# LayerNorm running totals moved from SBUF into two PSUM banks of aux (first and second norms)

A Trainium2 kernel in raw Bass, reviewed for correctness before it was run.

## The reference

~~~python
import math
import jax, jax.numpy as jnp
from jax import lax
import numpy as np
D_MODEL = 1024
BATCH = 1
SEQ = 1024
DEPTH = 1
MEM_LEN = 256
SB_HEADS = 8
SB_HEAD_DIM = D_MODEL // 16
SB_WIDTH = SB_HEADS * SB_HEAD_DIM
SB_BLOCK = 128
RET_HEADS = 4
RET_QK_DIM = D_MODEL // 8
RET_V_DIM = 2 * RET_QK_DIM
RET_QK_WIDTH = RET_HEADS * RET_QK_DIM
RET_V_WIDTH = RET_HEADS * RET_V_DIM
RET_CHUNK = 128
ROPE_BASE = 10000.0
N_BRANCHES = 2
OFF_SB_Q = 0
OFF_SB_K = OFF_SB_Q + SB_WIDTH
OFF_SB_V = OFF_SB_K + SB_WIDTH
OFF_RET_Q = OFF_SB_V + SB_WIDTH
OFF_RET_K = OFF_RET_Q + RET_QK_WIDTH
OFF_RET_V = OFF_RET_K + RET_QK_WIDTH
OFF_RET_G = OFF_RET_V + RET_V_WIDTH
OFF_GATE = OFF_RET_G + RET_V_WIDTH
IN_WIDTH = OFF_GATE + N_BRANCHES * D_MODEL
MEM_HEADS = 4
MEM_HEAD_DIM = D_MODEL // MEM_HEADS
FFN_HIDDEN = -(-8 * D_MODEL // (3 * 256)) * 256
DN_ALPHA = (2.0 * DEPTH) ** 0.25
DN_BETA = (8.0 * DEPTH) ** -0.25
LN_EPS = 1e-5
kernel_name = "hybrid_stickbreak_retention_deepnorm"
def layer_norm(x, g, b):
    xf = x.astype(jnp.float32)
    mu = jnp.mean(xf, -1, keepdims=True)
    var = jnp.mean(jnp.square(xf - mu), -1, keepdims=True)
    return ((xf - mu) * lax.rsqrt(var + LN_EPS)).astype(x.dtype) * g + b
def head_norm(x):
    xf = x.astype(jnp.float32)
    mu = jnp.mean(xf, -1, keepdims=True)
    var = jnp.mean(jnp.square(xf - mu), -1, keepdims=True)
    return (xf - mu) * lax.rsqrt(var + LN_EPS)
def rotary(x):
    S, d = x.shape[1], x.shape[-1]
    half = d // 2
    inv = 1.0 / (ROPE_BASE ** (jnp.arange(half, dtype=jnp.float32) / half))
    ang = jnp.arange(S, dtype=jnp.float32)[:, None] * inv[None, :]
    cos = jnp.cos(ang)[None, :, None, :]
    sin = jnp.sin(ang)[None, :, None, :]
    xf = x.astype(jnp.float32)
    x1, x2 = xf[..., :half], xf[..., half:]
    return jnp.concatenate([x1 * cos - x2 * sin, x1 * sin + x2 * cos], -1).astype(x.dtype)
def stick_breaking_attention(q, k, v):
    B, S, H, d = q.shape
    nb = S // SB_BLOCK
    qb = (q.astype(jnp.float32) * (d ** -0.5)).reshape(B, nb, SB_BLOCK, H, d).transpose(1, 0, 3, 2, 4)
    kf = k.astype(jnp.float32).transpose(0, 2, 1, 3)
    vf = v.astype(jnp.float32).transpose(0, 2, 1, 3)
    key_pos = jnp.arange(S)
    def one_block(args):
        q_blk, blk = args
        q_pos = blk * SB_BLOCK + jnp.arange(SB_BLOCK)
        mask = key_pos[None, :] < q_pos[:, None]
        z = jnp.einsum('bhqd,bhkd->bhqk', q_blk, kf)
        log_beta = jax.nn.log_sigmoid(z)
        log_rem = jnp.where(mask, jax.nn.log_sigmoid(-z), 0.0)
        later = lax.cumsum(log_rem, axis=3, reverse=True) - log_rem
        w = jnp.where(mask, jnp.exp(log_beta + later), 0.0)
        return jnp.einsum('bhqk,bhkd->bhqd', w, vf)
    out = lax.map(one_block, (qb, jnp.arange(nb)))
    return out.transpose(1, 0, 3, 2, 4).reshape(B, S, H * d)
def retention(q, k, v):
    B, S, H, dk = q.shape
    dv = v.shape[-1]
    nc = S // RET_CHUNK
    log_gamma = jnp.log1p(-jnp.exp2(-5.0 - jnp.arange(H, dtype=jnp.float32)))
    qc = (q.astype(jnp.float32) * (dk ** -0.5)).reshape(B, nc, RET_CHUNK, H, dk)
    kc = k.astype(jnp.float32).reshape(B, nc, RET_CHUNK, H, dk)
    vc = v.astype(jnp.float32).reshape(B, nc, RET_CHUNK, H, dv)
    idx = jnp.arange(RET_CHUNK, dtype=jnp.float32)
    rel = idx[:, None] - idx[None, :]
    decay = jnp.where(rel[None] >= 0,
                      jnp.exp(log_gamma[:, None, None] * jnp.maximum(rel, 0.0)[None]), 0.0)
    scores = jnp.einsum('bnihd,bnjhd->bnhij', qc, kc) * decay
    inner = jnp.einsum('bnhij,bnjhe->bnihe', scores, vc)
    k_decay = jnp.exp(log_gamma[None, :] * (RET_CHUNK - 1.0 - idx)[:, None])
    chunk_kv = jnp.einsum('bnjhd,jh,bnjhe->nbhde', kc, k_decay, vc)
    chunk_decay = jnp.exp(log_gamma * RET_CHUNK)[None, :, None, None]
    def step(state, kv):
        return state * chunk_decay + kv, state
    _, states = lax.scan(step, jnp.zeros((B, H, dk, dv), jnp.float32), chunk_kv)
    q_decay = jnp.exp(log_gamma[None, :] * (idx + 1.0)[:, None])
    cross = jnp.einsum('bnihd,ih,nbhde->bnihe', qc, q_decay, states)
    return (inner + cross).reshape(B, S, H, dv)
def memory_cross_attention(x, mem, w_q, w_kv, w_o):
    B, S, _ = x.shape
    q = (x @ w_q).reshape(B, S, MEM_HEADS, MEM_HEAD_DIM)
    kv = (mem @ w_kv).reshape(B, MEM_LEN, 2, MEM_HEADS, MEM_HEAD_DIM)
    k, v = kv[:, :, 0], kv[:, :, 1]
    s = jnp.einsum('bshd,bmhd->bhsm', q.astype(jnp.float32), k.astype(jnp.float32)) * (MEM_HEAD_DIM ** -0.5)
    p = jax.nn.softmax(s, axis=-1)
    o = jnp.einsum('bhsm,bmhd->bshd', p, v.astype(jnp.float32)).reshape(B, S, D_MODEL)
    return o.astype(x.dtype) @ w_o
def setup_inputs(seed: int = 0) -> dict:
    key = jax.random.key(seed)
    ks = jax.random.split(key, 24)
    nrm = lambda k, shape: jax.random.normal(k, shape, jnp.float32)
    def dense(k, fan_in, fan_out, scale=1.0):
        return nrm(k, (DEPTH, fan_in, fan_out)) * (fan_in ** -0.5) * scale
    gain = lambda k: 1.0 + 0.02 * nrm(k, (DEPTH, D_MODEL))
    bias = lambda k, n: 0.02 * nrm(k, (DEPTH, n))
    col_scale = jnp.concatenate([
        jnp.ones((OFF_SB_V,), jnp.float32),
        jnp.full((SB_WIDTH,), DN_BETA, jnp.float32),
        jnp.ones((2 * RET_QK_WIDTH,), jnp.float32),
        jnp.full((RET_V_WIDTH,), DN_BETA, jnp.float32),
        jnp.ones((RET_V_WIDTH + N_BRANCHES * D_MODEL,), jnp.float32)])
    mem_kv_scale = jnp.concatenate([jnp.ones((D_MODEL,), jnp.float32),
                                    jnp.full((D_MODEL,), DN_BETA, jnp.float32)])
    return {
        "x": nrm(ks[0], (BATCH, SEQ, D_MODEL)),
        "mem": nrm(ks[1], (BATCH, MEM_LEN, D_MODEL)),
        "w_in": dense(ks[2], D_MODEL, IN_WIDTH) * col_scale,
        "b_gate": bias(ks[3], N_BRANCHES * D_MODEL),
        "w_sb_o": dense(ks[4], SB_WIDTH, D_MODEL),
        "w_ret_o": dense(ks[5], RET_V_WIDTH, D_MODEL),
        "w_mix_o": dense(ks[6], D_MODEL, D_MODEL, DN_BETA),
        "ln1_g": gain(ks[7]),
        "ln1_b": bias(ks[8], D_MODEL),
        "w_mem_q": dense(ks[9], D_MODEL, D_MODEL),
        "w_mem_kv": dense(ks[10], D_MODEL, 2 * D_MODEL) * mem_kv_scale,
        "w_mem_o": dense(ks[11], D_MODEL, D_MODEL, DN_BETA),
        "ln2_g": gain(ks[12]),
        "ln2_b": bias(ks[13], D_MODEL),
        "w_ffn_in": dense(ks[14], D_MODEL, 2 * FFN_HIDDEN, DN_BETA),
        "w_ffn_out": dense(ks[15], FFN_HIDDEN, D_MODEL, DN_BETA),
        "ln3_g": gain(ks[16]),
        "ln3_b": bias(ks[17], D_MODEL),
    }
def reference(x, mem, w_in, b_gate, w_sb_o, w_ret_o, w_mix_o, ln1_g, ln1_b,
              w_mem_q, w_mem_kv, w_mem_o, ln2_g, ln2_b, w_ffn_in, w_ffn_out, ln3_g, ln3_b):
    B, S, _ = x.shape
    for l in range(DEPTH):
        h = x @ w_in[l]
        sb_q = h[..., OFF_SB_Q:OFF_SB_K].reshape(B, S, SB_HEADS, SB_HEAD_DIM)
        sb_k = h[..., OFF_SB_K:OFF_SB_V].reshape(B, S, SB_HEADS, SB_HEAD_DIM)
        sb_v = h[..., OFF_SB_V:OFF_RET_Q].reshape(B, S, SB_HEADS, SB_HEAD_DIM)
        r_q = rotary(h[..., OFF_RET_Q:OFF_RET_K].reshape(B, S, RET_HEADS, RET_QK_DIM))
        r_k = rotary(h[..., OFF_RET_K:OFF_RET_V].reshape(B, S, RET_HEADS, RET_QK_DIM))
        r_v = h[..., OFF_RET_V:OFF_RET_G].reshape(B, S, RET_HEADS, RET_V_DIM)
        r_g = h[..., OFF_RET_G:OFF_GATE]
        gates = jax.nn.sigmoid(h[..., OFF_GATE:] + b_gate[l]).reshape(B, S, N_BRANCHES, D_MODEL)
        y_sb = stick_breaking_attention(sb_q, sb_k, sb_v).astype(x.dtype) @ w_sb_o[l]
        ret = head_norm(retention(r_q, r_k, r_v)).reshape(B, S, RET_V_WIDTH)
        y_ret = (jax.nn.silu(r_g) * ret.astype(x.dtype)) @ w_ret_o[l]
        mix = (gates[:, :, 0] * y_sb + gates[:, :, 1] * y_ret) @ w_mix_o[l]
        x = layer_norm(DN_ALPHA * x + mix, ln1_g[l], ln1_b[l])
        xa = memory_cross_attention(x, mem, w_mem_q[l], w_mem_kv[l], w_mem_o[l])
        x = layer_norm(DN_ALPHA * x + xa, ln2_g[l], ln2_b[l])
        f = x @ w_ffn_in[l]
        ff = (jax.nn.silu(f[..., :FFN_HIDDEN]) * f[..., FFN_HIDDEN:]) @ w_ffn_out[l]
        x = layer_norm(DN_ALPHA * x + ff, ln3_g[l], ln3_b[l])
    return x
_drawn_inputs = setup_inputs
def setup_inputs(seed=0):
    import zlib
    import numpy as np
    out = dict(_drawn_inputs(seed))
    spreads = {}
    factors = {'b_gate': 38.346,
     'ln1_g': 7.769,
     'ln1_b': 8.092,
     'ln2_g': 7.929,
     'ln2_b': 7.542,
     'ln3_g': 8.162,
     'ln3_b': 8.212}
    for name, (base, spread) in spreads.items():
        noise = np.random.default_rng([zlib.crc32(name.encode()), seed]).standard_normal(out[name].shape)
        drawn = base * np.exp(spread * noise) if base else spread * noise
        out[name] = __import__('jax').numpy.asarray(drawn.astype(out[name].dtype))
    for name, factor in factors.items():
        out[name] = (out[name] * factor).astype(out[name].dtype)
    return out
~~~

## The kernel before

This version passed the check below.

Parts that the change does not touch are left out, as marked.

~~~python
from contextlib import ExitStack
import numpy as np
import concourse.bass as bass
from concourse import mybir
ALU = mybir.AluOpType
ACT = mybir.ActivationFunctionType
F32 = mybir.dt.float32
F32R = mybir.dt.float32r
AX_X = mybir.AxisListType.X
P = 128
D = 1024
SEQ = 1024
HALF = 512
KT = D // P
MEM = 256
SB_HEADS, SB_DIM = 8, 64
SB_PAIRS = SB_HEADS // 2
SB_WIDTH = SB_HEADS * SB_DIM
RET_HEADS, RET_QK, RET_V = 4, 128, 256
RET_WIDTH = RET_HEADS * RET_V
MEM_HEADS, MEM_DIM = 4, 256
FFN = 2816
FFN_TILES = FFN // P
ALPHA = 2.0 ** 0.25
EPS = 1e-5
QT = SEQ // P
MASKED = -1e30
BLK_SB_Q, BLK_SB_K, BLK_SB_V = 0, 4, 8
BLK_RET_Q, BLK_RET_K, BLK_RET_V, BLK_RET_G = 12, 16, 20, 28
BLK_GATE_SB, BLK_GATE_RET = 36, 44
CH_RET, CH_GRET, CH_SB, CH_GSB, CH_MIX, CH_MEM, CH_MO, CH_FFN = 0, 24, 40, 55, 64, 80, 104, 120
SRC_MIX, SRC_MEM, SRC_MO, SRC_FFN = 64, 72, 96, 104
U_RET, U_GRET, U_SB, U_GSB, U_MIX, U_MEM, U_MO, U_FFN = 0, 40, 56, 60, 74, 90, 114, 130
RU, XU = 10, 6
QUART = KT // 2
A11, A12, S2, S1, S3, A22, S4, A21 = range(8)
PLAIN_FORMS = (A11, A21, A12, A22)
PLAIN = 2
FORM_LIST = [(p, i) for p in range(PLAIN) for i in PLAIN_FORMS] + [
    (p, i) for p in range(PLAIN, FFN_TILES) for i in range(7)]
FORMS = len(FORM_LIST)
FORM_AT = {form: f for f, form in enumerate(FORM_LIST)}
PLAIN_PRODUCTS = 8 * PLAIN
PRODUCTS = PLAIN_PRODUCTS + 7 * (FFN_TILES - PLAIN)
SUMS = (S1, S2, S3, S4)
RING = 4
ADDS = KT - 1
TILES_BESIDE = {9: (0,), 10: (1, 2), 11: (3, 4), 12: (5, 6), 13: (7,)}
TURN_ORDER = (2, 3, 0, 1)
QUARTER = 256
SLOTS, TURNS = 6, 3
FIRST_OUTS = 6
LAST_TILES = [range(k, min(k + 4, FFN_TILES)) for k in range(0, FFN_TILES, 4)]
ITEMS = 2 * FFN_TILES + len(LAST_TILES)
SECTIONS = ((0, 512), (512, 256), (768, 256))
TAIL_DVE = 5
TAIL_ORDER = (0, 1, 5, 2, 6, 3, 7, 4)
STEPS = SB_PAIRS * QT
EARLY = 3
# ... lines 60 to 63 left out
def layer_program(nc, xT, memT, stream8, params, rope, consts, ret_branch, mid_x, hidden_store, outT):
    ctx = ExitStack()
    with ctx:
        def sem(name):
            return ctx.enter_context(nc.semaphore(name))
        def sb(stack, name, shape, dt=F32):
            return stack.enter_context(nc.sbuf_tensor(name, shape, dt))
# ... lines 71 to 89 left out
        with ExitStack() as st:
            y_acc = sb(st, "y_acc", [P, KT, HALF])
            y_total, y_total_sq, y_mean2, y_rstd = (
                sb(st, n, [P, HALF]) for n in ("y_total", "y_total_sq", "y_mean2", "y_rstd"))
        acc = sb(ctx, "acc", [P, KT, SEQ])
        w_raw = sb(ctx, "w_raw", [P, 2, D])
        w_hi = [sb(ctx, f"w_hi{s}", [P, D], F32R) for s in range(2)]
# ... lines 97 to 113 left out
            rp_hi, rp_lo = sb(st, "rp_hi", [P, 2, HALF], F32R), sb(st, "rp_lo", [P, 2, HALF], F32R)
            ret_out = sb(st, "ret_out", [P, 2, HALF])
            rt_sum, rt_sq = sb(st, "rt_sum", [P, HALF]), sb(st, "rt_sq", [P, HALF])
            rt_sum_hi, rt_sum_lo, rt_sq_hi, rt_sq_lo = (
                sb(st, n, [P, HALF], F32R) for n in ("rt_sum_hi", "rt_sum_lo", "rt_sq_hi", "rt_sq_lo"))
            r_mean2, r_rstd = sb(st, "r_mean2", [P, HALF]), sb(st, "r_rstd", [P, HALF])
            silu_g = sb(st, "silu_g", [P, 2, SEQ])
            diag = sb(st, "diag", [P, P])
            ret_ones = sb(st, "ret_ones", [P, P], F32R)
        with ExitStack() as st:
            ret_hi, ret_lo = sb(st, "ret_hi", [P, KT, SEQ], F32R), sb(st, "ret_lo", [P, KT, SEQ], F32R)
            gate_ret = sb(st, "gate_ret", [P, 2, SEQ])
        with ExitStack() as st:
            sb_out = sb(st, "sb_out", [P, 4, SEQ])
            with ExitStack() as s2:
                stick_set(s2, 0)
                stick = sb(s2, "stick", [P, 2, SEQ + 1])
                wT_hi, wT_lo = sb(s2, "wT_hi", [P, 2, SEQ], F32R), sb(s2, "wT_lo", [P, 2, SEQ], F32R)
                vT = sb(s2, "vT", [P, SEQ])
            for pieces in (sq_hi, sq_lo, sk_hi, sk_lo, sv_hi, sv_lo, beta):
                pieces.reverse()
            gate_sb = sb(st, "gate_sb", [P, EARLY, SEQ])
            with ExitStack() as s2:
                sb(s2, "gap1", [P, SEQ])
                sbo_hi, sbo_lo = sb(s2, "sbo_hi", [P, 4, SEQ], F32R), sb(s2, "sbo_lo", [P, 4, SEQ], F32R)
                gate_late = sb(s2, "gate_late", [P, KT - EARLY, SEQ])
        with ExitStack() as st:
            a_hi, a_lo = [], []
            for hf in range(2):
                a_hi.append(sb(st, f"a_hi{hf}", [P, KT, HALF], F32R))
                a_lo.append(sb(st, f"a_lo{hf}", [P, KT, HALF], F32R))
            square = sb(st, "square", [P, 2, HALF])
            total, total_sq = sb(st, "total", [P, HALF]), sb(st, "total_sq", [P, HALF])
            total_hi, total_lo, total_sq_hi, total_sq_lo = (
                sb(st, n, [P, HALF], F32R) for n in ("total_hi", "total_lo", "total_sq_hi", "total_sq_lo"))
            ln_mean2, ln_rstd = sb(st, "ln_mean2", [P, HALF]), sb(st, "ln_rstd", [P, HALF])
        with ExitStack() as st:
            t_hi, t_lo = {}, {}
            for j in (2, 3):
                t_hi[j], t_lo[j] = (sb(st, f"t{j}_{n}", [P, QUART, HALF], F32R) for n in ("hi", "lo"))
            with ExitStack() as s2:
                sums_c = sb(s2, "sums_c", [P, HALF])
            with ExitStack() as s2:
                sb(s2, "gap2", [P, HALF])
                early_hi, early_lo = sb(s2, "early_hi", [P, 4, HALF], F32R), sb(s2, "early_lo", [P, 4, HALF], F32R)
            h_raw = sb(st, "h_raw", [P, TURNS, HALF])
            with ExitStack() as s2:
                y_sq, y_t = sb(s2, "y_sq", [P, 4, HALF]), sb(s2, "y_t", [P, 2, HALF])
            h_hi, h_lo = sb(st, "h_hi", [P, TURNS, HALF], F32R), sb(st, "h_lo", [P, TURNS, HALF], F32R)
            w_next = sb(st, "w_next", [P, 2, D])
            sums_a = sb(st, "sums_a", [P, 3, HALF])
            with ExitStack() as s2:
                b12_hi, b12_lo = sb(s2, "b12_hi", [P, QUART, HALF], F32R), sb(s2, "b12_lo", [P, QUART, HALF], F32R)
            t_hi[4] = sb(st, "t4_hi", [P, QUART, HALF], F32R)
            t_lo[4] = sb(st, "t4_lo", [P, QUART, HALF], F32R)
            sums_b = sb(st, "sums_b", [P, 2, HALF])
        with ExitStack() as st:
            w_turns = sb(st, "w_turns", [P, 2, 2, D], F32R)
            far2_hi, far2_lo = sb(st, "far2_hi", [P, 4, HALF], F32R), sb(st, "far2_lo", [P, 4, HALF], F32R)
            sb(st, "gap3", [P, 13, HALF])
            far3_hi, far3_lo = sb(st, "far3_hi", [P, 2, HALF], F32R), sb(st, "far3_lo", [P, 2, HALF], F32R)
            w_sixth = sb(st, "w_sixth", [P, 2, D], F32R)
            y_total_hi, y_total_lo, y_total_sq_hi, y_total_sq_lo = (
                sb(st, n, [P, HALF], F32R) for n in ("y_total_hi", "y_total_lo", "y_total_sq_hi", "y_total_sq_lo"))
        with ExitStack() as st:
            ln_t = sb(st, "ln_t", [P, 4, HALF])
            mem_raw = sb(st, "mem_raw", [P, KT, MEM])
            mem_hi, mem_lo = sb(st, "mem_hi", [P, KT, MEM], F32R), sb(st, "mem_lo", [P, KT, MEM], F32R)
            mk_hi, mk_lo = sb(st, "mk_hi", [P, 2, MEM], F32R), sb(st, "mk_lo", [P, 2, MEM], F32R)
            mv_T = sb(st, "mv_T", [P, 2, MEM])
            mv_hi, mv_lo = sb(st, "mv_hi", [P, 2, MEM_DIM], F32R), sb(st, "mv_lo", [P, 2, MEM_DIM], F32R)
            with ExitStack() as s2:
                mq_hi, mq_lo = sb(s2, "mq_hi", [P, 2, SEQ], F32R), sb(s2, "mq_lo", [P, 2, SEQ], F32R)
                prob = [sb(s2, f"prob{hf}", [P, 4, MEM]) for hf in range(2)]
                pT_hi = [sb(s2, f"pT_hi{hf}", [P, 2, HALF], F32R) for hf in range(2)]
                pT_lo = [sb(s2, f"pT_lo{hf}", [P, 2, HALF], F32R) for hf in range(2)]
                neg_max, row_sum, inv_sum = ([sb(s2, f"{n}{hf}", [P, 4]) for hf in range(2)]
                                             for n in ("neg_max", "row_sum", "inv_sum"))
        unit = ctx.enter_context(nc.psum_tensor("unit", [P, 2, SEQ], F32))
        aux = ctx.enter_context(nc.psum_tensor("aux", [P, 4, HALF], F32))
        w_loaded = [sem(f"w_loaded{s}") for s in range(2)]
        w_hi_done, w_split, chunk_started = sem("w_hi_done"), sem("w_split"), sem("chunk_started")
        one_ready = sem("one_ready")
        consts_loaded, consts_ready = sem("consts_loaded"), sem("consts_ready")
        x_loaded = [sem(f"x_loaded{k}") for k in range(KT)]
        x_hi_done, x_split = sem("x_hi_done"), sem("x_split")
        unit_ready = sem("unit_ready")
        unit_drained = [sem(f"unit_drained{s}") for s in range(2)]
        rope_loaded, rope_products, rotated, rot_hi, rot_split = (
            sem(n) for n in ("rope_loaded", "rope_products", "rotated", "rot_hi", "rot_split"))
        rv_hi_done = sem("rv_hi_done")
        rz_ready, rp_hi_done, diag_masked, diag_hi, diag_lo, rp_split = (
            sem(n) for n in ("rz_ready", "rp_hi_done", "diag_masked", "diag_hi", "diag_lo", "rp_split"))
        ret_copied, rt_added, rt_hi, rt_split, norm_ready = (
            sem(n) for n in ("ret_copied", "rt_added", "rt_hi", "rt_split", "norm_ready"))
        r_mean_sq, r_var, r_std, r_rstd_ready, ret_centered, ret_normed, ret_gated = (
            sem(n) for n in ("r_mean_sq", "r_var", "r_std", "r_rstd_ready", "ret_centered", "ret_normed", "ret_gated"))
        ret_hi_done, ret_split = sem("ret_hi_done"), sem("ret_split")
        stick_edge, fill_ready, fill_drained = sem("stick_edge"), sem("fill_ready"), sem("fill_drained")
        qk_hi, fill_hi, v_turned, sv_hi_done, sv_split, z_ready, z_masked, z_read, stick_scanned = (
            sem(n) for n in ("qk_hi", "fill_hi", "v_turned", "sv_hi_done", "sv_split", "z_ready", "z_masked", "z_read",
                             "stick_scanned"))
        acc_saved, acc_back = sem("acc_saved"), sem("acc_back")
        w_ready, wt_ready, wt_hi, wt_split, sbo_ready, sbo_stored = (
            sem(n) for n in ("w_ready", "wt_ready", "wt_hi", "wt_split", "sbo_ready", "sbo_stored"))
        sbo_hi_done, sbo_split, branch_summed = sem("sbo_hi_done"), sem("sbo_split"), sem("branch_summed")
        mem_loaded, mem_hi_done, mem_split = sem("mem_loaded"), sem("mem_hi_done"), sem("mem_split")
        mkq_hi, s_ready, max_ready, neg_ready, exp_done, inv_ready, prob_ready = (
            sem(n) for n in ("mkq_hi", "s_ready", "max_ready", "neg_ready", "exp_done", "inv_ready", "prob_ready"))
        turn_ready, turn_hi, turn_split = sem("turn_ready"), sem("turn_hi"), sem("turn_split")
        t_ready, t_hi_done, t_split_pool, t_split_dve, form_summed = (
            sem(n) for n in ("t_ready", "t_hi_done", "t_split_pool", "t_split_dve", "form_summed"))
        p1_held, u2_held, p5_held, u3_held, c11_done, c22_done, c21_done, c12_done = (
# ... lines 227 to 235 left out
        class Norm:
            def __init__(self, tag):
                (self.summed, self.squared, self.total_added, self.square_added, self.total_ready, self.total_hi,
                 self.total_split, self.sums_taken, self.mean_sq, self.var, self.std, self.inverted, self.centered,
                 self.scaled, self.a_hi, self.a_split, self.affine, self.hi, self.done) = (
                    sem(f"{tag}_{n}") for n in (
                        "summed", "squared", "total_added", "square_added", "total_ready", "total_hi",
                        "total_split", "sums_taken", "mean_sq", "var", "std", "inverted", "centered",
                        "scaled", "a_hi", "a_split", "affine", "hi", "done"))
# ... lines 245 to 249 left out
        def turn_slot(n, j):
            if j == 3:
                return acc[:, QUART + TURN_ORDER[n], half(0)]
            m = (3 * n + j) % 6
            return sums_c[:] if m == 5 else sum_slot(m)
# ... lines 255 to 322 left out
        def _(sp):
# ... lines 324 to 367 left out
            for q in range(2 * KT):
# ... lines 369 to 372 left out
                sp.wait_ge(n2.affine, q + 1)
                sp.dma_start(mid_x[k][:, half(hf)], acc[:, k, half(hf)]).then_inc(mid_stored[hf], 16)
            for p in range(FFN_TILES):
                sp.wait_ge(w_split, CH_FFN + FORM_AT[p, S4 if p >= PLAIN else A22] + 1)
# ... lines 377 to 406 left out
        def _(pool):
# ... lines 408 to 435 left out
            def normed_part_lo(q):
                hf, k = divmod(q, KT)
                hi, lo = normed_x(hf, k)
                pool.wait_ge(n2.hi, q + 1)
                pool.tensor_tensor(lo, acc[:, k, half(hf)], f32(hi), ALU.subtract).then_inc(n2.done, 1)
            def turn_lo(n):
                k = TURN_ORDER[n]
# ... lines 443 to 515 left out
        def _(pe):
# ... lines 517 to 753 left out
            def sums(m, hf):
                pe.wait_ge(m.total_split, hf + 1)
                for b, (hi, lo) in enumerate(((total_hi, total_lo), (total_sq_hi, total_sq_lo))):
                    pe.matmul(aux[:, 2 * b + hf, :], ln_ones[:], lo[:], start=True, stop=False, skip_group_check=True)
                    x = pe.matmul(aux[:, 2 * b + hf, :], ln_ones[:], hi[:], start=False, stop=True, skip_group_check=True)
# ... lines 759 to 984 left out
        def _(act):
            for k in range(KT):
                act.dma_start(acc[:, k, :], xT[k * P:(k + 1) * P, :]).then_inc(x_loaded[k], 16)
            for k in range(KT):
                act.wait_ge(x_loaded[k], 16)
                act.activation(x_hi[:, k, :], acc[:, k, :], ACT.Copy).then_inc(x_hi_done, 1)
            with act.Fori(0, RET_HEADS) as h:
                def ready(k):
# ... lines 993 to 1052 left out
            for k in range(KT):
                act.wait_ge(ret_gated, max(k + 1, 2 * RET_HEADS - 2))
                act.activation(ret_hi[:, k, :], acc[:, k, :], ACT.Copy).then_inc(ret_hi_done, 1)
            def gate_of(n):
                j = n > 0
# ... lines 1058 to 1062 left out
            def save_branch(n):
                act.wait_ge(unit_drained[n == KT - 1], U_GRET // 2 + (KT if n == KT - 1 else n + 2))
                act.dma_start(ret_branch[n], acc[:, n, :]).then_inc(acc_saved, 16)
            gate_of(0)
            gate_of(1)
# ... lines 1068 to 1127 left out
                                       aux[0:SB_DIM, 2, hd * 2 * P:(hd + 1) * 2 * P], ACT.Copy).then_inc(sbo_stored, 1)
            act.wait_ge(sbo_stored, 8 * SB_PAIRS)
            for n in range(KT):
                act.dma_start(acc[:, n, :], ret_branch[n]).then_inc(acc_back, 16)
            for k in range(4):
                act.wait_ge(sbo_stored, 8 * SB_PAIRS)
                act.activation(sbo_hi[:, k, :], sb_out[:, k, :], ACT.Copy).then_inc(sbo_hi_done, 1)
            for j in range(4):
                n = EARLY + j
                act.wait_ge(unit_ready, U_GSB + j + 1)
                act.activation(gate_late[:, j, :], unit[:, j % 2, :], ACT.Sigmoid, bias=par[:, 48 + n:49 + n]
                               ).then_inc(unit_drained[j % 2], 1)
            for hf in range(2):
                act.wait_ge(unit_ready, U_GSB + 5 + hf)
                act.activation(gate_late[:, 4, half(hf)], unit[:, hf, half(hf)], ACT.Sigmoid, bias=par[:, 55:56]
                               ).then_inc(unit_drained[hf], 1)
            def split_a(m, hf, k):
                act.activation(a_hi[hf][:, k, :], acc[:, k, half(hf)], ACT.Copy).then_inc(m.a_hi, 1)
            def single_hi(c):
                act.wait_ge(w_loaded[c % 2], (c // 2 + 1) * 16)
                act.wait_ge(chunk_started, c)
                act.activation(w_hi[c % 2][:], w_raw[:, c % 2, :], ACT.Copy).then_inc(w_hi_done, 1)
            def square_of(m, q):
                hf, n = divmod(q, KT)
                act.wait_ge(m.summed, q + 1)
                if q > 1:
                    act.wait_ge(m.square_added, ADDS * hf + (max(1, n - 2) if n > 1 else n - 1))
                act.activation(square[:, n % 2, :], acc[:, n, half(hf)], ACT.Square).then_inc(m.squared, 1)
            def total_hi_parts(m, hf):
                if hf:
                    act.wait_ge(m.sums_taken, hf)
                act.wait_ge(m.total_added, ADDS * (hf + 1))
                act.activation(total_hi[:], total[:], ACT.Copy).then_inc(m.total_hi, 1)
                act.wait_ge(m.square_added, ADDS * (hf + 1))
                act.activation(total_sq_hi[:], total_sq[:], ACT.Copy).then_inc(m.total_hi, 1)
            def mean_square(m, hf):
                act.wait_ge(m.sums_taken, hf + 1)
                if hf:
                    act.wait_ge(m.inverted, hf)
                act.activation(ln_mean2[:], aux[:, hf, :], ACT.Square).then_inc(m.mean_sq, 1)
            def root(m, hf):
                act.wait_ge(m.var, hf + 1)
                act.activation(ln_mean2[:], ln_rstd[:], ACT.Sqrt).then_inc(m.std, 1)
            def beside_residual(m, which, chunk, last_chunk, tile, others):
                for q in range(1, 2 * KT):
                    if chunk + q + 1 <= last_chunk:
                        single_hi(chunk + q + 1)
                    if q == KT - 1:
                        act.activation(root_table[:, which:which + 1], one[:], ACT.Sqrt)
                    square_of(m, q - 1)
                    if q == KT:
                        total_hi_parts(m, 0)
                    if q == KT + 1:
                        mean_square(m, 0)
                        root(m, 0)
                    for k in TILES_BESIDE.get(q - 1, ()):
                        tile(k)
                    if q in others:
                        others[q]()
            def normed_tile(q):
                hf, k = divmod(q, KT)
                act.wait_ge(n1.scaled, q + 1)
                act.activation(ln_t[:, q % 4, :], ln_t[:, q % 4, :], ACT.Identity, scale=par[:, k:k + 1],
                               bias=par[:, 8 + k:9 + k]).then_inc(n1.affine, 1)
                act.wait_ge(n1.affine, q + 1)
                act.activation(x_hi[:, k, half(hf)], ln_t[:, q % 4, :], ACT.Copy).then_inc(n1.hi, 1)
            for k in range(KT):
# ... lines 1195 to 1220 left out
            def mem_head(h, more):
# ... lines 1222 to 1232 left out
                def store(hf, k):
                    act.wait_ge(unit_ready, h * XU + (base + k))
                    r = acc[:, bass.ds(h * 2, 2), hf * HALF:(hf + 1) * HALF] if more else \
                        acc[:, 2 * h:2 * h + 2, hf * HALF:(hf + 1) * HALF]
                    act.activation(r, unit[:, k % 2, :].rearrange("p (a t) -> p a t", a=2), ACT.Copy
                                   ).then_inc(unit_drained[k % 2], 1)
# ... lines 1239 to 1296 left out
            def normed_part(q):
                hf, k = divmod(q, KT)
                act.wait_ge(n2.scaled, q + 1)
                act.activation(acc[:, k, half(hf)], ln_t[:, q % 4, :], ACT.Identity, scale=par[:, 16 + k:17 + k],
                               bias=par[:, 24 + k:25 + k]).then_inc(n2.affine, 1)
                act.wait_ge(n2.affine, q + 1)
                act.activation(normed_x(hf, k)[0], acc[:, k, half(hf)], ACT.Copy).then_inc(n2.hi, 1)
            def first_forms():
                form_hi_part(0)
# ... lines 1306 to 1415 left out
            def y_total_hi_parts(s):
                n = SECTIONS[s][1]
                for j, (hi, total_) in enumerate(((y_total_hi, y_total), (y_total_sq_hi, y_total_sq))):
# ... lines 1419 to 1422 left out
                    if s:
                        act.wait_ge(n2.sums_taken, 2 + s)
                    act.activation(hi[:, 0:n], total_[:, section(s)], ACT.Copy).then_inc(n2.total_hi, 1)
            def y_mean_square(s):
                n = SECTIONS[s][1]
# ... lines 1428 to 1477 left out
        def _(dve):
            dve.memset(f32(ret_ones[:]), 1.0 / RET_V).then_inc(consts_ready, 1)
            dve.memset(f32(ln_ones[:]), 1.0 / D)
            for k in range(KT):
                dve.wait_ge(x_hi_done, k + 1)
                dve.tensor_tensor(x_lo[:, k, :], acc[:, k, :], f32(x_hi[:, k, :]), ALU.subtract).then_inc(x_split, 1)
                if k == 0:
                    dve.memset(diag[:], 0.0).then_inc(consts_ready, 1)
            dve.wait_ge(consts_loaded, 64)
            with dve.Fori(0, RET_HEADS) as h:
                def ready(k):
                    dve.wait_ge(unit_ready, h * RU + (U_RET + k + 1))
                for w in range(2):
# ... lines 1491 to 1501 left out
                    dve.wait_ge(unit_drained[w], h * 5 + 1)
                    dve.tensor_tensor(tmp_a[:], tmp_a[:], tmp_b[:], ALU.add).then_inc(rotated, 1)
                    dve.wait_ge(rot_hi, h * 2 + (w + 1))
                    dve.tensor_tensor((rq_lo, rk_lo)[w][:], tmp_a[:], f32((rq_hi, rk_hi)[w][:]), ALU.subtract
# ... lines 1506 to 1510 left out
                def add_blocks(hf):
                    dve.wait_ge(ret_copied, h * 2 + (hf + 1))
                    dve.wait_ge(rt_split, h * 2 + hf)
                    dve.tensor_tensor(rt_sum[:], head_out(hf)[:, 0, :], head_out(hf)[:, 1, :], ALU.add).then_inc(rt_added, 1)
                    dve.wait_ge(unit_drained[(7 + hf) % 2], h * 5 + (4 + hf))
                    dve.tensor_tensor(rt_sq[:], tmp_b[:, 0:HALF], tmp_b[:, HALF:SEQ], ALU.add).then_inc(rt_added, 1)
                def sums_hi(hf):
                    dve.wait_ge(norm_ready, h * 2 + hf)
# ... lines 1519 to 1526 left out
                def center(hf):
# ... lines 1528 to 1530 left out
                    dve.scalar_tensor_tensor(out=r_rstd[:], in0=aux[:, head_bank(hf, 1), :], scalar=EPS, in1=r_mean2[:],
                                             op0=ALU.add, op1=ALU.subtract).then_inc(r_var, 1)
                    dve.tensor_tensor(head_out(hf), head_out(hf), aux[:, head_bank(hf, 0), None, :].to_broadcast([P, 2, HALF]),
                                      ALU.subtract
                                      ).then_inc(ret_centered, 1)
                def scale(hf):
# ... lines 1537 to 1540 left out
                    dve.wait_ge(ret_centered, m)
                    dve.tensor_tensor(acc[:, bass.ds(h * 2, 2), hf * HALF:(hf + 1) * HALF], head_out(hf),
                                      r_rstd[:, None, :].to_broadcast([P, 2, HALF]), ALU.mult).then_inc(ret_normed, 1)
                dve.wait_ge(rz_ready, h * 10 + 1)
# ... lines 1545 to 1578 left out
                for e in range(2):
                    r = acc[:, bass.ds(h * 2 + e, 1), :].rearrange("p a t -> p (a t)")
                    dve.tensor_tensor(r, r, silu_g[:, e, :], ALU.mult).then_inc(ret_gated, 1)
            for k in range(KT):
                dve.wait_ge(ret_hi_done, k + 1)
                dve.tensor_tensor(ret_lo[:, k, :], acc[:, k, :], f32(ret_hi[:, k, :]), ALU.subtract).then_inc(ret_split, 1)
            for n in range(KT):
                j = n == KT - 1
# ... lines 1587 to 1589 left out
                else:
                    dve.wait_ge(unit_drained[0], U_GRET // 2 + 1)
                dve.tensor_tensor(acc[:, n, :], unit[:, j, :], gate_ret[:, n % 2, :], ALU.mult).then_inc(unit_drained[j], 1)
            dve.wait_ge(unit_drained[1], U_SB // 2)
            dve.memset(stick[:, :, SEQ:SEQ + 1], 1.0).then_inc(stick_edge, 1)
# ... lines 1595 to 1602 left out
            def mask_z(g):
                n = (g % QT + 1) * P
                dve.wait_ge(z_ready, 2 * g + 2)
                dve.tensor_tensor(unit[:, :, n - P:n], unit[:, :, n - P:n], neg[:, None, :].to_broadcast([P, 2, P]),
                                  ALU.add).then_inc(z_masked, 2)
            def scan(g, hd):
                n = (g % QT + 1) * P
# ... lines 1610 to 1652 left out
            def add_branch(n):
# ... lines 1654 to 1658 left out
                else:
                    dve.wait_ge(unit_drained[0], U_GSB // 2 + 3)
                    dve.wait_ge(unit_drained[1], U_GSB // 2 + 3)
                    gate = gate_late[:, n - EARLY, :]
                dve.tensor_tensor(gate, gate, unit[:, j, :], ALU.mult).then_inc(unit_drained[j], 1)
                dve.wait_ge(unit_drained[j], U_GSB // 2 + 4 + n // 2)
                dve.tensor_tensor(acc[:, n, :], acc[:, n, :], gate, ALU.add).then_inc(branch_summed, 1)
            def split_a(m, hf, k):
                dve.wait_ge(m.a_hi, hf * KT + k + 1)
                dve.tensor_tensor(a_lo[hf][:, k, :], acc[:, k, half(hf)], f32(a_hi[hf][:, k, :]), ALU.subtract
                                  ).then_inc(m.a_split, 1)
            for n in range(KT):
                add_branch(n)
                if n:
                    split_a(n1, 0, n - 1)
            split_a(n1, 0, KT - 1)
            for k in range(KT):
                split_a(n1, 1, k)
            def residual(m, first, q):
                hf, n = divmod(q, KT)
                r = acc[:, n, half(hf)]
                dve.wait_ge(unit_ready, first + q + 1)
                dve.scalar_tensor_tensor(out=r, in0=f32(x_hi[:, n, half(hf)]), scalar=ALPHA, in1=residual_bank(q),
                                         op0=ALU.mult, op1=ALU.add).then_inc(unit_drained[q % 2], 1)
                dve.wait_ge(unit_drained[q % 2], first // 2 + q // 2 + 1)
                dve.scalar_tensor_tensor(out=r, in0=f32(x_lo[:, n, half(hf)]), scalar=ALPHA, in1=r, op0=ALU.mult,
                                         op1=ALU.add).then_inc(m.summed, 1)
                if n == 0:
                    return
                dve.wait_ge(m.summed, q + 1)
                if n > 1:
                    dve.wait_ge(m.total_added, ADDS * hf + n - 1)
                dve.tensor_tensor(total[:], acc[:, 0, half(hf)] if n == 1 else total[:], r, ALU.add
                                  ).then_inc(m.total_added, 1)
                dve.wait_ge(m.squared, q + 1)
                if n > 1:
                    dve.wait_ge(m.square_added, ADDS * hf + n - 1)
                dve.tensor_tensor(total_sq[:], square[:, 0, :] if n == 1 else total_sq[:], square[:, n % 2, :], ALU.add
                                  ).then_inc(m.square_added, 1)
            def total_lo_parts(m, hf):
                dve.wait_ge(m.total_hi, 2 * hf + 1)
                dve.tensor_tensor(total_lo[:], total[:], f32(total_hi[:]), ALU.subtract)
                dve.wait_ge(m.total_hi, 2 * hf + 2)
                dve.tensor_tensor(total_sq_lo[:], total_sq[:], f32(total_sq_hi[:]), ALU.subtract
                                  ).then_inc(m.total_split, 1)
            def variance(m, hf):
                dve.wait_ge(m.mean_sq, hf + 1)
                dve.scalar_tensor_tensor(out=ln_rstd[:], in0=aux[:, 2 + hf, :], scalar=EPS, in1=ln_mean2[:],
                                         op0=ALU.add, op1=ALU.subtract).then_inc(m.var, 1)
            def invert(m, hf):
                dve.wait_ge(m.std, hf + 1)
                dve.reciprocal(ln_rstd[:], ln_mean2[:]).then_inc(m.inverted, 1)
            def center(m, q, freed):
                hf, k = divmod(q, KT)
                if q >= 4:
                    dve.wait_ge(freed, q - 3)
                dve.tensor_tensor(ln_t[:, q % 4, :], acc[:, k, half(hf)], aux[:, hf, :], ALU.subtract
                                  ).then_inc(m.centered, 1)
            def scale(m, q):
                dve.wait_ge(m.inverted, q // KT + 1)
                dve.wait_ge(m.centered, q + 1)
                dve.tensor_tensor(ln_t[:, q % 4, :], ln_t[:, q % 4, :], ln_rstd[:], ALU.mult).then_inc(m.scaled, 1)
            def residual_halves(m, first, freed):
                for q in range(2 * KT):
                    residual(m, first, q)
                    if q == KT - 1:
                        total_lo_parts(m, 0)
                    if q == KT:
                        variance(m, 0)
                        invert(m, 0)
                    for k in TILES_BESIDE.get(q, ()):
                        center(m, k, freed)
                    for k in TILES_BESIDE.get(q, ()):
                        scale(m, k)
                    if q == 2 * KT - 2 and m is n1:
                        for k in range(0, KT, 4):
# ... lines 1735 to 1812 left out
            def turn(n):
                k = TURN_ORDER[n]
                dve.wait_ge(n2.affine, KT + QUART + k + 1)
                b11, b21, b12, b22 = (acc[:, k + QUART * row, half(hf)] for hf in range(2) for row in range(2))
                t1, t2, t3, t4 = (turn_slot(n, j) for j in range(4))
                if n > 1:
# ... lines 1819 to 1838 left out
            def weight_sum(p, j):
# ... lines 1840 to 1850 left out
                if j in (1, 3):
                    dve.wait_ge(form_summed, n - (j == 3))
                out, l, r, op = ((s1, a21, a22, ALU.add), (s2, s1, a11, ALU.subtract),
                                 (form_source(p, S3), a11, a21, ALU.subtract),
                                 (form_source(p, S4), a12, s2, ALU.subtract))[j]
# ... lines 1856 to 1879 left out
            def sum_c11(p):
                dve.wait_ge(unit_ready, product_count(p, A12))
                dve.wait_ge(p1_held, p - PLAIN + 1)
                dve.wait_ge(hidden_ready, 2 * p - 1)
                dve.tensor_tensor(gated[:, half(0)], held[:, 0, :], product_bank(p, A12), ALU.add).then_inc(c11_done, 1)
            def sum_c22(p):
                dve.wait_ge(unit_ready, product_count(p, S3))
                dve.wait_ge(p5_held, p - PLAIN + 1)
                dve.wait_ge(u3_held, p - PLAIN + 1)
                if p > 1:
                    dve.wait_ge(hidden_stored[p % 2], 16 * (p // 2))
                dve.tensor_tensor(hidden[:, p % 2, half(1)], held[:, 2, :], product_bank(p, S3), ALU.add
                                  ).then_inc(c22_done, 1)
            def sum_c21(p):
# ... lines 1894 to 1897 left out
            def sum_c12(p):
                dve.wait_ge(unit_ready, product_count(p, S4))
                dve.wait_ge(u2_held, p - PLAIN + 1)
                dve.wait_ge(hidden_ready, 2 * p)
                dve.tensor_tensor(gated[:, half(1)], held[:, 1, :], product_bank(p, S4), ALU.add).then_inc(c12_done, 1)
            def gate_hidden(p, hf):
                dve.wait_ge(gate_ready, 2 * p + hf + 1)
# ... lines 1905 to 1933 left out
            def y_sum(j, o, bank, cols):
# ... lines 1935 to 1937 left out
                dve.scalar_tensor_tensor(out=r, in0=r, scalar=ALPHA, in1=bank[:, 0:cols.stop - cols.start], op0=ALU.mult,
                                         op1=ALU.add).then_inc(n2.summed, 1)
            def y_add(j, o, cols):
                n = cols.stop - cols.start
# ... lines 1942 to 1944 left out
                l = y_acc[:, 0, cols] if o == 1 else y_total[:, cols]
                dve.tensor_tensor(y_total[:, cols], l, y_acc[:, o, cols], ALU.add
                                  ).then_inc(n2.total_ready if o == KT - 1 else n2.total_added, 1)
                dve.wait_ge(n2.squared, 2 * KT + j + 1)
                if o > 1:
                    dve.wait_ge(n2.square_added, 2 * ADDS + j)
                l = y_sq[:, (j - 1) % 4, 0:n] if o == 1 else y_total_sq[:, cols]
                x = dve.tensor_tensor(y_total_sq[:, cols], l, y_sq[:, j % 4, 0:n], ALU.add)
                x.then_inc(n2.square_added, 2 if o == 1 else 1)
            def y_total_lo_parts(s):
                n = SECTIONS[s][1]
                for j, (hi, lo, total_) in enumerate(((y_total_hi, y_total_lo, y_total),
                                                      (y_total_sq_hi, y_total_sq_lo, y_total_sq))):
                    dve.wait_ge(n2.total_hi, 4 + 2 * s + j + 1)
                    x = dve.tensor_tensor(lo[:, 0:n], total_[:, section(s)], f32(hi[:, 0:n]), ALU.subtract)
                x.then_inc(n2.total_split, 1)
            def y_variance(s):
                n = SECTIONS[s][1]
                dve.wait_ge(n2.mean_sq, (3, 4, 6)[s])
                dve.scalar_tensor_tensor(out=y_rstd[:, 0:n], in0=stat_bank(s, 1), scalar=EPS, in1=y_mean2[:, 0:n],
                                         op0=ALU.add, op1=ALU.subtract).then_inc(n2.var, 1)
            def y_invert(s):
                n = SECTIONS[s][1]
# ... lines 1968 to 2044 left out
FILL_USE = (0, 0, 1, 1, 2, 3, 4, 5)
# ... lines 2046 to 2050 left out
FILL_ENDS = {8 * p + qt: 6 * p + FILL_USE[qt] for p in range(SB_PAIRS) for qt in (1, 3, 4, 5, 6, 7)}
FILL_SPLITS = {8 * p + qt: CH_SB + 4 + 3 * p + j for p in range(SB_PAIRS) for j, qt in enumerate((2, 4, 6))}
FILLS = 6 * SB_PAIRS
# ... lines 2054 to 2097 left out
def kernel(x, mem, w_in, b_gate, w_sb_o, w_ret_o, w_mix_o, ln1_g, ln1_b, w_mem_q, w_mem_kv, w_mem_o, ln2_g, ln2_b,
# ... lines 2099 to 2115 left out
    args = [nc.dram_tensor(n, a.shape, mybir.dt.from_np(a.dtype), kind="ExternalInput").ap() for n, a in arrays.items()]
    args.append(nc.dram_tensor("outT", (D, SEQ), F32, kind="ExternalOutput").ap())
    for n, tiles in (("ret_branch", KT), ("mid_x", KT), ("hidden_store", FFN_TILES)):
        args.insert(-1, nc.dram_tensor(n, (tiles, P, SEQ), F32, kind="Internal").ap())
# ... lines 2120 to 2123 left out
~~~

## The change

The running sums over feature tiles, `total` and `total_sq`, leave SBUF and become views of `aux[:, 1, :]` and `aux[:, 3, :]`. These two banks are idle while the first half's statistics use banks 0 and 2, and the second half's statistics overwrite them only once the totals have been split. VectorE still accumulates and ScalarE still takes the high pieces, both now through PSUM. The norm scope becomes 4 KiB per partition smaller.

~~~diff
--- before.py
+++ after.py
@@ -142,9 +142,8 @@
             for hf in range(2):
                 a_hi.append(sb(st, f"a_hi{hf}", [P, KT, HALF], F32R))
                 a_lo.append(sb(st, f"a_lo{hf}", [P, KT, HALF], F32R))
             square = sb(st, "square", [P, 2, HALF])
-            total, total_sq = sb(st, "total", [P, HALF]), sb(st, "total_sq", [P, HALF])
             total_hi, total_lo, total_sq_hi, total_sq_lo = (
                 sb(st, n, [P, HALF], F32R) for n in ("total_hi", "total_lo", "total_sq_hi", "total_sq_lo"))
             ln_mean2, ln_rstd = sb(st, "ln_mean2", [P, HALF]), sb(st, "ln_rstd", [P, HALF])
         with ExitStack() as st:
@@ -190,8 +189,9 @@
                 neg_max, row_sum, inv_sum = ([sb(s2, f"{n}{hf}", [P, 4]) for hf in range(2)]
                                              for n in ("neg_max", "row_sum", "inv_sum"))
         unit = ctx.enter_context(nc.psum_tensor("unit", [P, 2, SEQ], F32))
         aux = ctx.enter_context(nc.psum_tensor("aux", [P, 4, HALF], F32))
+        total, total_sq = aux[:, 1, :], aux[:, 3, :]
         w_loaded = [sem(f"w_loaded{s}") for s in range(2)]
         w_hi_done, w_split, chunk_started = sem("w_hi_done"), sem("w_split"), sem("chunk_started")
         one_ready = sem("one_ready")
         consts_loaded, consts_ready = sem("consts_loaded"), sem("consts_ready")
@@ -1156,11 +1156,11 @@
             def total_hi_parts(m, hf):
                 if hf:
                     act.wait_ge(m.sums_taken, hf)
                 act.wait_ge(m.total_added, ADDS * (hf + 1))
-                act.activation(total_hi[:], total[:], ACT.Copy).then_inc(m.total_hi, 1)
+                act.activation(total_hi[:], total, ACT.Copy).then_inc(m.total_hi, 1)
                 act.wait_ge(m.square_added, ADDS * (hf + 1))
-                act.activation(total_sq_hi[:], total_sq[:], ACT.Copy).then_inc(m.total_hi, 1)
+                act.activation(total_sq_hi[:], total_sq, ACT.Copy).then_inc(m.total_hi, 1)
             def mean_square(m, hf):
                 act.wait_ge(m.sums_taken, hf + 1)
                 if hf:
                     act.wait_ge(m.inverted, hf)
@@ -1687,20 +1687,20 @@
                     return
                 dve.wait_ge(m.summed, q + 1)
                 if n > 1:
                     dve.wait_ge(m.total_added, ADDS * hf + n - 1)
-                dve.tensor_tensor(total[:], acc[:, 0, half(hf)] if n == 1 else total[:], r, ALU.add
+                dve.tensor_tensor(total, acc[:, 0, half(hf)] if n == 1 else total, r, ALU.add
                                   ).then_inc(m.total_added, 1)
                 dve.wait_ge(m.squared, q + 1)
                 if n > 1:
                     dve.wait_ge(m.square_added, ADDS * hf + n - 1)
-                dve.tensor_tensor(total_sq[:], square[:, 0, :] if n == 1 else total_sq[:], square[:, n % 2, :], ALU.add
+                dve.tensor_tensor(total_sq, square[:, 0, :] if n == 1 else total_sq, square[:, n % 2, :], ALU.add
                                   ).then_inc(m.square_added, 1)
             def total_lo_parts(m, hf):
                 dve.wait_ge(m.total_hi, 2 * hf + 1)
-                dve.tensor_tensor(total_lo[:], total[:], f32(total_hi[:]), ALU.subtract)
+                dve.tensor_tensor(total_lo[:], total, f32(total_hi[:]), ALU.subtract)
                 dve.wait_ge(m.total_hi, 2 * hf + 2)
-                dve.tensor_tensor(total_sq_lo[:], total_sq[:], f32(total_sq_hi[:]), ALU.subtract
+                dve.tensor_tensor(total_sq_lo[:], total_sq, f32(total_sq_hi[:]), ALU.subtract
                                   ).then_inc(m.total_split, 1)
             def variance(m, hf):
                 dve.wait_ge(m.mean_sq, hf + 1)
                 dve.scalar_tensor_tensor(out=ln_rstd[:], in0=aux[:, 2 + hf, :], scalar=EPS, in1=ln_mean2[:],
~~~

## The check

The check is the build for the chip, then a run in the instruction-level simulator with its race detector on. The run must end, and the outputs must be finite and agree with the reference within bounds. The ways it can end:

A. it passes
B. a data race: two accesses to the same memory (SBUF, PSUM or DRAM) that nothing orders, a PSUM bank conflict among them
C. a semaphore race: a wait that different increments can meet, or an increment or clear that is not ordered with a wait and can change what the wait sees
D. deadlock or hang: instructions wait on each other for ever, whether the build finds the cycle, the simulator stops, or the run times out
E. NaN or inf turns up in an output or on the way
F. wrong values: finite, but they differ from the reference by more than the check allows
G. a read of memory that was never written or still holds another tile's data, or an access out of bounds
H. the build refuses the kernel: no space, an operand or instruction that the hardware rules do not allow, or a check of the builder such as low-precision accumulation
I. the chip stops the program with an error

## The review, before the run

**PSUM banks.** In `sums(m, hf)`, PE writes `aux[:, 2 * b + hf, :]`.
- For half 0 these are banks 0 and 2, so PE never touches the totals in 1 and 3.
- For half 1 they are banks 1 and 3. PE first waits `m.total_split >= 2`, which the last VectorE read of `total_sq` raises. That read follows the read of `total` in program order, and ScalarE's reads precede both through `m.total_hi`. Safe.

**Bank conflicts, ScalarE against VectorE.**
- ScalarE copies bank 1 after `total_added` reaches 7 or 14. VectorE is then in bank 3, or held at `dve.wait_ge(m.total_hi, 2 * hf + 1)`.
- ScalarE then copies bank 3 while VectorE reads bank 1. VectorE reads bank 3 only after the next `total_hi`. Safe.

**Operand rules.** Each changed `tensor_tensor` has at most one PSUM input; `r`, `square`, `total_hi` and `total_sq_hi` are in SBUF. Outputs to PSUM are fp32. The seed at `n == 1` writes before any read, and the sums matmuls use `start=True`, so stale written-bits do not matter.

**Earlier users of aux.** Attention and memory matmuls precede the residual units on PE, and `unit_ready` carries that order to VectorE. The hidden `residual_bank` and first FFN products leave a little doubt.

**SBUF layout.** This deserves the least trust. The scopes are opened and closed one after another, so they lie over the same addresses, and `gap1`, `gap2` and `gap3` show that the overlay is deliberate. Deleting two tensors moves every later tensor of the scope down. Offsets below are in 2 KiB units from the scope base.
- Norm scope: `a_hi`/`a_lo` 0–32, `square` 32–34. Before: `total` 34, `total_sq` 35, the four pieces 36–39, `ln_mean2` 40, `ln_rstd` 41. After: pieces 34–37, `ln_mean2` 38, `ln_rstd` 39.
- FFN scope: `t2`/`t3` 0–16, `h_raw` 16–19, `h_hi`/`h_lo` 19–25, `w_next` 25–29, `sums_a` 29–32, `b12_hi` 32–36, `b12_lo` 36–40, `sums_b` 40–42.

Previously `ln_mean2` and `ln_rstd` sat under `sums_b`, clear of `b12`. Now `ln_rstd` is exactly `b12_lo[:, 3, :]`.

The name `b12` and the `b11, b21, b12, b22` rows in `turn` indicate that these buffers are `normed_x(1, k)` for k < 4. Tiles q = 8..11 of the second norm would therefore write them. On Pool, `normed_part_lo(11)` waits `n2.hi >= 12` and writes `b12_lo[:, 3, :]`.

VectorE still reads `ln_rstd[:]` in `scale(n2, 12..15)`. `center` for q = 15 waits only for `freed >= 12`, because `ln_t` has four slots. Scales 12–15 therefore fall around the time tile 11 is split.

No wait places Pool's write after `scale(n2, 15)`. `n2.hi` at 12 implies only that scale 11 is done. The two accesses are unordered, and if Pool comes first, the later tiles are multiplied by low residues instead of the reciprocal deviation.

**Other overlays.**
- `gate_late` (32–42) is finished before any residual on VectorE. Safe.
- Memory scope: `pT_hi` 33–37, `pT_lo` 37–41. These are written after the probabilities, which depend on the finished first norm. On the way back, the second norm's pieces follow all memory matmuls through `unit_ready`. Safe.
- `ln_mean2` under `b12_lo[:, 2, :]` is dead after `invert`. The four pieces are dead once the sums have run. Safe.

**Semaphores and numerics.** No count changed, so no new deadlock. The accumulation order and fp32 arithmetic are unchanged. SBUF use does not grow.

The race detector should report Pool's write against VectorE's read before any output is compared. The remaining doubt is that `normed_x` is not shown.

Chances: A 8%, B 81%, C 1%, D 1%, E 1%, F 5%, G 1%, H 2%, I 0%.

Forecast: B

## The result

The version read memory that it had not written, or went out of bounds.

~~~text
RuntimeError: Attempt to read data for sbuf tensor ln_rstd (id: 97) accessed memory that's potentially conflicting with
  - b12_lo (line 70, 
~~~

## The repair

A later version passed the same check. Against the failing version:

~~~diff
--- before.py
+++ after.py
@@ -137,18 +137,19 @@
                 sb(s2, "gap1", [P, SEQ])
                 sbo_hi, sbo_lo = sb(s2, "sbo_hi", [P, 4, SEQ], F32R), sb(s2, "sbo_lo", [P, 4, SEQ], F32R)
                 gate_late = sb(s2, "gate_late", [P, KT - EARLY, SEQ])
         with ExitStack() as st:
             a_hi, a_lo = [], []
             for hf in range(2):
                 a_hi.append(sb(st, f"a_hi{hf}", [P, KT, HALF], F32R))
                 a_lo.append(sb(st, f"a_lo{hf}", [P, KT, HALF], F32R))
             square = sb(st, "square", [P, 2, HALF])
+            sb(st, "gap4", [P, 2, HALF])
             total_hi, total_lo, total_sq_hi, total_sq_lo = (
                 sb(st, n, [P, HALF], F32R) for n in ("total_hi", "total_lo", "total_sq_hi", "total_sq_lo"))
             ln_mean2, ln_rstd = sb(st, "ln_mean2", [P, HALF]), sb(st, "ln_rstd", [P, HALF])
         with ExitStack() as st:
             t_hi, t_lo = {}, {}
             for j in (2, 3):
                 t_hi[j], t_lo[j] = (sb(st, f"t{j}_{n}", [P, QUART, HALF], F32R) for n in ("hi", "lo"))
             with ExitStack() as s2:
                 sums_c = sb(s2, "sums_c", [P, HALF])
~~~

## Why

The fault is the deletion of `total, total_sq = sb(st, "total", [P, HALF]), sb(st, "total_sq", [P, HALF])` from the norm scope. The accumulation in PSUM is not at fault. The scopes are opened and closed in turn, so their tensors lie over the same SBUF addresses, and each tensor's place follows from the sizes of those allocated before it.

Count in units of one `[P, HALF]` fp32 tensor, 2 KiB per partition, from the common base.

- Norm scope before the change: `a_hi`/`a_lo` 0–32, `square` 32–34, `total` 34, `total_sq` 35, the four pieces 36–39, `ln_mean2` 40, `ln_rstd` 41.
- Norm scope after the change: `square` 32–34, the pieces 34–37, `ln_mean2` 38, `ln_rstd` 39.
- FFN scope, unchanged: the `t2`/`t3` pieces 0–16, `h_raw` 16–19, `h_hi`/`h_lo` 19–25, `w_next` 25–29, `sums_a` 29–32, `b12_hi` 32–36, `b12_lo` 36–40. After that inner scope closes, the `t4` pieces take 32–40 and `sums_b` is at 40–42.

In the passing version `ln_rstd` lay under `sums_b`. In the failing one it is `b12_lo[:, 3, :]`. The message names exactly this pair: a read of `ln_rstd` touched memory that also belongs to `b12_lo`.

The lifetimes overlap in the second norm. VectorE reads `ln_rstd[:]` in `scale(m, q)` up to the last tile of the second half. Meanwhile `normed_part_lo(q)` on Pool writes the low piece of each finished tile after `pool.wait_ge(n2.hi, q + 1)`.

`turn` takes `b12` from half 1, feature tiles 0 to 3, so `b12_lo[:, 3, :]` would be the low piece of q = 11. The wait for `n2.hi` at 12 shows that scale 11 is done and says nothing of scales 12 to 15. Once `b12_lo` has been written there, a later read through the name `ln_rstd` meets bytes that now belong to another tensor, and the simulator's refusal fits that.

The repair is one line, `sb(st, "gap4", [P, 2, HALF])`, placed after `square`. It takes the two units that were removed, so the pieces return to 36–39, `ln_mean2` to 40 and `ln_rstd` to 41. `ln_rstd` and `b12_lo` then share no byte.

This is a cure and not a silencing, since no check is relaxed and the live reciprocal deviation can no longer be overwritten by `b12_lo`. The norm scope again reaches unit 42, so its end gets no lower, although `total` and `total_sq` are gone from SBUF.

The repair leaves every line of the PSUM move as it is, and that version passes. The move to `aux[:, 1, :]` and `aux[:, 3, :]` is therefore not the cause.

Some points stay open. `normed_x` and the second norm's loops are in lines left out, and the message is cut off. The exact trip of the refused read, and whether other tensors were also listed, are not shown.

## On a chip

It could do harm on a chip: nothing in the lines shown holds the write of `b12_lo` back until the last `scale` has read `ln_rstd`, so late tiles could be multiplied by low residues and come out wrong without an error. This rests on the code, and on the Trainium skill's "Trainium Architecture — The Big Picture", which says that engines run in parallel and that unsynchronised access to the same memory is a real hazard. It was not run on a chip.

## The review in hindsight

The review named the cause but chose another letter. Its decisive step was to count both scopes in 2 KiB units and conclude "Now `ln_rstd` is exactly `b12_lo[:, 3, :]`"; the message names the same two tensors, and the repair restores the old offsets.

The step that went wrong is "The race detector should report Pool's write against VectorE's read before any output is compared." It assumed, without checking, which check of the simulator would speak first. The review itself allowed that Pool might come first, but carried that order only to wrong values.

Two differently named tensors on the same bytes can also fall under another rule: a read of bytes that now belong to a different tensor can be refused at the read, as the message shows here for `ln_rstd`. The separate `sb(...)` allocations `ln_rstd` and `b12_lo` showed this before any run. The code did not fix which report would come first, so B was not unreasonable, but 1% for G was too low.

Clearing the PSUM banks was right, since the repaired version keeps that move and passes.

## What to carry to other kernels

When a tensor is removed from a scope whose addresses overlay other scopes, recompute the offset of every later tensor there, and compare lifetimes with whatever lies at the new offsets. The tensor that breaks may be one that the change never mentions. If only the placement mattered, a gap of the removed size in the same position restores it, as it did here. Two names on the same bytes can be refused as a read of another tensor's memory, so a forecast should weigh that beside a data race.
